# A change to a kernel

A Trainium2 kernel in raw Bass. Each change is traced through the code before it is run; then its result is given, and at the end why.

## The inputs

From the reference program:

~~~python
D_MODEL = 1024
BATCH = 1
SEQ = 512
DEPTH = 1
DEC_BATCH = 8
DEC_SEQ = 1
PAST_LEN = 4096
PAGE_SIZE = 128
D_A = D_MODEL
D_B = D_MODEL
N_MEM = 256
N_XHEADS = 4
D_XHEAD = D_MODEL // N_XHEADS
D_X = N_XHEADS * D_XHEAD
N_BRANCH = 3
K_A = 3
K_B = 31
D_FF = -(-8 * D_MODEL // (3 * 256)) * 256
SPLIT_SIZES = (D_A, D_A, D_A, D_B, D_B, D_X, N_BRANCH * D_MODEL)
D_IN = sum(SPLIT_SIZES)
EPS = 1e-6
kernel_name = "gated_branch_conv_xattn_decoder_step"
_drawn_inputs = setup_inputs
def setup_inputs(seed: int = 0) -> dict:
    key = jax.random.key(seed)
    ks = jax.random.split(key, 32)
    f32 = jnp.float32
    def nrm(k, shape, scale):
        return jax.random.normal(k, shape, f32) * scale
    def gain(k, shape):
        return 1.0 + 0.05 * jax.random.normal(k, shape, f32)
    L = DEPTH
    return {
        "x_prompt": nrm(ks[0], (BATCH, SEQ, D_MODEL), 1.0),
        "x_sample": nrm(ks[1], (DEC_BATCH, DEC_SEQ, D_MODEL), 1.0),
        "mem_prompt": nrm(ks[2], (BATCH, N_MEM, D_MODEL), 1.0),
        "cache_mem_k": nrm(ks[3], (L, DEC_BATCH, N_MEM, N_XHEADS, D_XHEAD), 1.0),
        "cache_mem_v": nrm(ks[4], (L, DEC_BATCH, N_MEM, N_XHEADS, D_XHEAD), 1.0),
        "state_conv_a": nrm(ks[5], (L, DEC_BATCH, K_A - 1, D_A), 1.0),
        "state_conv_b": nrm(ks[6], (L, DEC_BATCH, K_B - 1, D_B), 1.0),
        "norm_mix": gain(ks[7], (L, D_MODEL)),
        "w_in": nrm(ks[8], (L, D_MODEL, D_IN), D_MODEL ** -0.5),
        "b_gate": nrm(ks[9], (L, N_BRANCH * D_MODEL), 0.1),
        "conv_a_w": nrm(ks[10], (L, K_A, D_A), K_A ** -0.5),
        "w_out_a": nrm(ks[11], (L, D_A, D_MODEL), D_A ** -0.5),
        "conv_b_w": nrm(ks[12], (L, K_B, D_B), K_B ** -0.5),
        "conv_b_bias": nrm(ks[13], (L, D_B), 0.1),
        "ln_b_g": gain(ks[14], (L, D_B)),
        "ln_b_b": nrm(ks[15], (L, D_B), 0.1),
        "w_out_b": nrm(ks[16], (L, D_B, D_MODEL), D_B ** -0.5),
        "norm_mem": gain(ks[17], (L, D_MODEL)),
        "w_k": nrm(ks[18], (L, D_MODEL, N_XHEADS, D_XHEAD), D_MODEL ** -0.5),
        "w_v": nrm(ks[19], (L, D_MODEL, N_XHEADS, D_XHEAD), D_MODEL ** -0.5),
        "w_out_x": nrm(ks[20], (L, D_X, D_MODEL), D_X ** -0.5),
        "w_o": nrm(ks[21], (L, D_MODEL, D_MODEL), D_MODEL ** -0.5),
        "norm_ffn": gain(ks[22], (L, D_MODEL)),
        "w_ff_gate": nrm(ks[23], (L, D_MODEL, D_FF), D_MODEL ** -0.5),
        "w_ff_up": nrm(ks[24], (L, D_MODEL, D_FF), D_MODEL ** -0.5),
        "w_ff_down": nrm(ks[25], (L, D_FF, D_MODEL), D_FF ** -0.5),
        "norm_final": gain(ks[26], (D_MODEL,)),
    }
def setup_inputs(seed=0):
    import zlib
    import numpy as np
    out = dict(_drawn_inputs(seed))
    spreads = {}
    factors = {'ln_b_g': 3.178}
    for name, (base, spread) in spreads.items():
        noise = np.random.default_rng([zlib.crc32(name.encode()), seed]).standard_normal(out[name].shape)
        drawn = base * np.exp(spread * noise) if base else spread * noise
        out[name] = __import__('jax').numpy.asarray(drawn.astype(out[name].dtype))
    for name, factor in factors.items():
        out[name] = (out[name] * factor).astype(out[name].dtype)
    return out
~~~

## The kernel

This version passes the check below. Parts that the changes do not touch are left out, as marked.

~~~python
import itertools
from contextlib import ExitStack
import numpy as np
import concourse.bass as bass
from concourse import mybir
P = 128
D = 1024
KT = D // P
TP, TS = 512, 8
TOK = TP + TS
HALF = TOK // 2
N_MEM, NH, DH = 256, 4, 256
K_A, K_B = 3, 31
D_FF = 2816
FT = D_FF // P
CW = 256
HK = KT // 2
EPS = 1e-6
BATCHES = ((0, 2), (2, 4), (4, 7))
PAD = K_B - 1
SLOT = PAD + TOK
SG = 2 + TOK
MA = 16
WARM = 16
COL_AB, COL_AC, COL_AX, COL_BV, COL_BG, COL_Q, COL_GATE = (n * D for n in range(7))
BR_A, BR_B, BR_X = range(3)
(R_CB, R_MIX, R_BG, R_CA, R_CBIAS, R_LNG, R_LNB, R_FFN, R_MEM, R_ALL) = (
    0, 31, 32, 35, 38, 39, 40, 41, 42, 43)
PAR = R_MEM * KT
C_KV, C_B, C_Q, C_CX, C_X, C_BA, C_A, C_GB, C_OB, C_WO, C_F, C_D, C_END = (
    0, 8, 16, 20, 28, 36, 40, 48, 52, 56, 60, 82, 94)
C_DMA = C_B + 2
def number_uses():
    T, n = {}, 0
    def use(name, count=1):
        nonlocal n
        T[name] = n
        n += count
# ... lines 39 to 86 left out
def decoder_step(nc, x_prompt, x_sample, mem_prompt, cache_mem_k, cache_mem_v, state_conv_a,
# ... lines 88 to 92 left out
    ALU, ACT, AX = mybir.AluOpType, mybir.ActivationFunctionType, mybir.AxisListType
    T = number_uses()
    def chunks(w):
        return w.rearrange("(k p) n -> p k n", p=P)
# ... lines 97 to 100 left out
    wfg, wfu, wfd = (chunks(w[0]) for w in (w_ff_gate, w_ff_up, w_ff_down))
    kcache, vcache = (c[0].rearrange("s m h e -> (s m) (h e)").rearrange("(p a) c -> p a c", a=MA)
                      for c in (cache_mem_k, cache_mem_v))
    kout, vout = (o[0, 0].rearrange("m h e -> m (h e)").rearrange("(t p) c -> p t c", p=P)
# ... lines 105 to 108 left out
    sc_dram = nc.dram_tensor("sc_scratch", [NH, P, MA], f32).ap()
    p_dram = nc.dram_tensor("p_scratch", [NH, P, MA], f32).ap()
    SB_ROWS = TS * PAD // 2
    base = -(-nc.sbuf_base // 32) * 32
    used = {}
    def align(off):
        return -(-off // 32) * 32
    def at(name, shape, dt, off):
        size = 4 * int(np.prod(shape[1:]))
        used[name] = off + size
        return nc.alloc_sbuf_tensor_at(name, shape, dt, offset=base + off)
    CH_B = KT * CW * 4
    o_raw, o_wh, o_wl = 0, 2 * CH_B, 4 * CH_B
    o_bh = 6 * CH_B
    ACTV = KT * TOK
    BIG = 3 * ACTV
    o_bl = o_bh + 4 * BIG
    o_ub = o_bl + 4 * BIG
    o_mg = align(o_ub + 4 * (KT + 1) * SLOT)
    o_h = o_mg + 4 * ACTV
    o_sm = o_h + 4 * ACTV
    w_raw = at("w_raw", [P, 2, KT, CW], f32, o_raw)
    w_h = at("w_h", [P, 2, KT, CW], f32r, o_wh)
    w_l = at("w_l", [P, 2, KT, CW], f32r, o_wl)
    big_h = at("big_h", [P, BIG], f32r, o_bh)
    big_l = at("big_l", [P, BIG], f32r, o_bl)
    def part(big, n, words=ACTV, inner=TOK, skip=0):
        return big[:, n * ACTV + skip:n * ACTV + skip + words].rearrange("p (k t) -> p k t", t=inner)
    xn = [part(b, 0) for b in (big_h, big_l)]
    br = [part(b, 1) for b in (big_h, big_l)]
    zb = [part(b, 2) for b in (big_h, big_l)]
    mn = [part(b, 1, KT * N_MEM, N_MEM) for b in (big_h, big_l)]
    kT = [part(b, 2, KT * N_MEM, N_MEM) for b in (big_h, big_l)]
    vM = [part(b, 2, 2 * D, D, KT * N_MEM) for b in (big_h, big_l)]
    mid = [b[:, 0:FT * TOK].rearrange("p (k t) -> p k t", t=TOK) for b in (big_h, big_l)]
    mid_f = [b[:, 0:FT * TOK] for b in (big_h, big_l)]
    o_p2h, o_p2l = o_bh + 8 * ACTV, o_bl + 8 * ACTV
    x_st = at("x_st", [P, 4, D], f32, o_bh)
    xT = at("xT", [P, KT, TOK], f32, o_bl)
    nrm_2 = at("nrm_2", [P, KT, P], f32, o_p2h)
    xs_st = at("xs_st", [TS, D], f32, o_ub)
    hsum = at("hsum", [P, TOK], f32, o_p2l + 4 * D)
    tail = 4 * FT * TOK
    rms = at("rms", [P, TOK], f32, o_bh + tail)
    sgf = at("sgf", [P, 2, TOK], f32, o_bl + tail)
    ubyb = at("ubyb", [P, KT + 1, SLOT], f32, o_ub)
    merged = at("merged", [P, KT, TOK], f32, o_mg)
    yA = at("yA", [P, KT, TOK], f32, o_h)
    sgB = at("sgB", [P, KT, TOK], f32, o_h)
    h_sb = at("h_sb", [P, KT, TOK], f32, o_h)
    stage = [at(f"stage{n}", [P, D], f32, o_ub + 4 * D * n if n < 8 else o_h + 4 * D * (n - 6))
             for n in range(10)]
    par = at("par", [P, 3, P], f32, o_h)
    kv_f = at("kv_f", [P, 2, 2, CW], f32, o_h + 4 * D)
    gm_row = at("gm_row", [KT, P], f32, o_h + 8 * D)
    q_hl = [at(f"q_{n}", [P, 2, TOK], f32r, o_h + 8 * TOK * i) for i, n in enumerate("hl")]
    pt_hl = [at(f"pt_{n}", [P, 2, TP], f32r, o_h + 16 * TOK + 8 * TP * i) for i, n in enumerate("hl")]
    k_st = at("k_st", [P, MA, DH], f32, o_mg)
    v_st = [at("v_st0", [P, MA, DH], f32, o_mg), at("v_st1", [P, MA, DH], f32, o_p2h)]
    o_acc = at("o_acc", [P, 2, 2, DH], f32, o_p2l)
    ln_sum = at("ln_sum", [P, TOK], f32, o_p2l)
    uao = at("uao", [TS + 2, D], f32, o_p2h)
    hg = [at(f"hg_{n}", [P, KT, TOK], f32r, o_ub + 4 * ACTV * i) for i, n in enumerate("hl")]
    y_st = at("y_st", [P, 4, D], f32, o_ub)
    ys_st = at("ys_st", [TS, D], f32, o_ub + 16 * D)
    gfin = at("gfin", [P, D], f32, o_ub + 20 * D)
    junk = at("junk", [P, D], f32, o_ub + 24 * D)
    o = o_sm
    sg = at("sg", [P, 2, SG], f32, o)
    p_f = at("p_f", [P, 4, N_MEM], f32, o)
    nrm_t = at("nrm_t", [P, KT, P], f32, o)
    ubo = at("ubo", [PAD + TS, D], f32, o)
    o = align(o + 8 * SG)
    qrep = at("qrep", [P, 2, DH], f32, o)
    p32 = at("p32", [NH * TS, N_MEM], f32, o)
    o += 8 * DH
    ident = at("ident", [P, P], f32, o)
    o += 4 * P
    prm = at("prm", [P, R_ALL, KT], f32, o)
    o += 4 * KT * R_ALL
    ysb = at("ysb", [P, KT, TS], f32, o)
    o += 4 * KT * TS
    ysa = at("ysa", [P, KT, TS], f32, o)
    o += 4 * KT * TS
    ua_tail = at("ua_tail", [P, KT, TS + 2], f32, o)
    o += 4 * KT * (TS + 2)
    sc = at("sc", [P, NH, MA], f32, o)
    o += 256
    pT = at("pT", [P, NH, MA], f32, o)
    o += 256
    sel = at("sel", [P, TS], f32, o)
    o += 32
# ... lines 201 to 206 left out
    mx32, nb32, rsum32, rrec32 = (st[0:NH * TS, 32 + n:33 + n] for n in range(4))
    ssy, rfin, t_ = st[:, 36:51], st[:, 51:56], st[:, 56:64]
    assert base + o <= nc.sbuf_usable_end, (base + o, nc.sbuf_usable_end)
    junk_norm = at("junk_norm", [P, D], f32, o_bh + 4 * (ACTV + KT * N_MEM))
    def flat(t):
        return t[:, :, :].rearrange("p a b -> p (a b)")
    prm_f, ubyb_f, merged_f, yA_f = flat(prm), flat(ubyb), flat(merged), flat(yA)
    def param(tile, row):
        if isinstance(tile, int):
            return prm[:, row, tile:tile + 1]
        return prm_f[:, bass.ds(tile + row * KT, 1)]
    ctx = ExitStack()
    with ctx:
        acc = [ctx.enter_context(nc.psum_tensor(f"acc{n}", [P, 2, 512], f32)) for n in range(4)]
        def sem(name):
            return ctx.enter_context(nc.semaphore(name))
        acc_done = sem("acc_done")
        acc_read = sem("acc_read")
# ... lines 225 to 234 left out
        const_made = sem("const_made")
        ident_made = sem("ident_made")
        stats_clear = sem("stats_clear")
        table_loaded = sem("table_loaded")
        refined = sem("refined")
        sumsq = sem("sumsq")
        meansq = sem("meansq")
        rootsq = sem("rootsq")
        row_scaled = sem("row_scaled")
        nrm_hi = sem("nrm_hi")
        nrm_lo = sem("nrm_lo")
        kv_hi = sem("kv_hi")
        mv_hi = sem("mv_hi")
        kv_lo = sem("kv_lo")
        kv_stored = [sem("kv_stored0"), sem("kv_stored1")]
        state_sum = sem("state_sum")
        pads = sem("pads")
        b_sig = sem("b_sig")
        ubo_stored = sem("ubo_stored")
        q_hi = sem("q_hi")
        at_hi = sem("at_hi")
        at_exp = sem("at_exp")
        at_max = sem("at_max")
        at_step = sem("at_step")
        k_loaded = [sem("k_loaded0"), sem("k_loaded1")]
        v_loaded = [[sem(f"v_loaded{h}{n}") for n in range(2)] for h in range(2)]
        k_used = sem("k_used")
        sel_made = sem("sel_made")
        sc_out = sem("sc_out")
        sc_rows = sem("sc_rows")
        p_out = sem("p_out")
        p_cols = sem("p_cols")
        v_step = sem("v_step")
        ss_max = sem("ss_max")
        ss_exp = sem("ss_exp")
        ss_step = sem("ss_step")
        cv_step = sem("cv_step")
        cs_step = sem("cs_step")
        c_copied = sem("c_copied")
        u_used = sem("u_used")
        ca_step = sem("ca_step")
# ... lines 276 to 314 left out
        def halves(use):
            return acc[use % 4][:, :, 0:HALF]
        def turn(c):
            if isinstance(c, int):
                return (c - C_DMA) // 2 + 1
            i, per_pass, offset = c
            return i * (per_pass // 2) + ((offset - C_DMA) // 2 + 1)
        def ob(n):
            return T[f"ob{n // 2}"] + n % 2
        z_tmp = [ubyb[:, KT, 0:TOK], sg[:, 0, 0:TOK]]
        def two(ap):
            return ap.rearrange("p (h t) -> p h t", h=2)
        def f(ap):
            return ap.bitcast(f32)
        @block.sync
        def _(sp):
            def load(c, slot, src, col, k0=0, kn=KT):
                if isinstance(c, int) and c < C_DMA + 2:
                    if c >= 2:
                        sp.wait_ge(w_sub, 2 * c - 2)
                else:
                    sp.wait_ge(w_rest[slot], turn(c) * 16 - 16)
                sp.dma_start(w_raw[:, slot, 0:kn, :], src[:, k0:k0 + kn, bass.ds(col, CW)]) \
                    .then_inc(w_loaded[slot], 16)
            def rows(n, src):
                count = src.shape[0]
                sp.dma_start(stage[n][0:count, :], src).then_inc(row_in[n], 16)
            def x_rows(n):
                rows(2 + n, x_prompt[0, n * P:(n + 1) * P, :])
# ... lines 344 to 362 left out
            def pairs(c0, bodies, sources):
                with sp.Fori(0, bodies) as i:
                    for j in range(4):
                        src, col = sources[j % 2]
                        load((i, 4, c0 + j), j % 2, src, i * (2 * CW) + (col + (j // 2) * CW))
# ... lines 368 to 382 left out
            for j in range(4):
                load(C_WO + j, j % 2, wo, j * CW)
            sp.dma_start(conv_b_sample[0, :, 0:PAD - 1, :], state_conv_b[0, :, 1:PAD, :]).then_inc(stored, 16)
            sp.dma_start(conv_a_sample[0, :, 0:1, :], state_conv_a[0, :, 1:2, :]).then_inc(stored, 16)
            with sp.Fori(0, FT // 2) as i:
# ... lines 388 to 393 left out
            for s in range(2):
                sp.wait_ge(kv_stored[s], 16 * 4)
            sp.wait_ge(ubo_stored, 32)
            sp.wait_ge(uao_stored, 32)
            sp.wait_ge(y_out, 16 * 5)
        @block.gpsimd
        def _(pool):
# ... lines 401 to 409 left out
            nc.gpsimd.affine_select(out=sel[:, :], in_=sel[:, :], compare_op=ALU.is_ge, fill=0.0, base=0,
                                    pattern=[[-MA, TS]], channel_multiplier=1).then_inc(sel_made, 1)
            pool.wait_ge(sel_made, 2)
            nc.gpsimd.affine_select(out=sel[:, :], in_=sel[:, :], compare_op=ALU.is_ge, fill=0.0, base=MA - 1,
                                    pattern=[[MA, TS]], channel_multiplier=-1).then_inc(sel_made, 1)
            for c in range(C_DMA):
                if c >= 2:
# ... lines 417 to 428 left out
        def _(act):
            def done(use):
                act.wait_ge(acc_done, use + 1)
            def hi_part(slot):
                for s in range(2):
                    ks = slice(s * HK, (s + 1) * HK)
                    nc.scalar.activation(w_h[:, slot, ks, :], w_raw[:, slot, ks, :], ACT.Copy).then_inc(w_hi, 1)
            def negative(slot):
                nc.scalar.activation(w_l[:, slot, :, :], w_raw[:, slot, :, :], ACT.Copy, scale=-1.0).then_inc(w_neg, 1)
            def split(c, slot, last_use=None):
                act.wait_ge(w_loaded[slot], (c // 2 + 1) * 16)
                if c >= 2:
                    act.wait_ge(hi_used, c - 1)
                hi_part(slot)
                if c >= C_DMA:
                    done(last_use)
                    negative(slot)
            def split_in_loop(i, per_body, c0, j, last_use):
                act.wait_ge(w_loaded[j % 2], i * (8 * per_body) + 16 * ((c0 + j) // 2 + 1))
                act.wait_ge(hi_used, i * per_body + (c0 + j - 1))
                hi_part(j % 2)
                done(last_use)
                negative(j % 2)
            act.wait_ge(stats_clear, 1)
            nc.scalar.activation(rfin[:, 0:1], rfin[:, 0:1], ACT.Sqrt).then_inc(table_loaded, 1)
            act.dma_start(gm_row[:, :], norm_mem.rearrange("a (k p) -> (a k) p", p=P)).then_inc(gm_in, 16)
            def parameters(w, row, count, first=0):
                src = w.rearrange("r (t p) -> (r t) p", p=P)
                a = row * KT + first
                act.dma_start(par[a % P:a % P + count, a // P, :], src[first:first + count, :]).then_inc(prow_in, 16)
# ... lines 459 to 464 left out
            def squares(n, rows):
                act.wait_ge(row_in[n], 16)
                act.wait_ge(sumsq, n)
                nc.scalar.activation(junk_norm[0:rows, :], stage[n][0:rows, :], ACT.Square,
                                     accum_out=ss[0:rows, n:n + 1]).then_inc(sumsq, 1)
            def norm_tile(use, dst, cols, rows, src=nrm_t):
                act.wait_ge(acc_read, use + 1)
                nc.scalar.activation(dst[:, :, cols], src[:, :, 0:rows], ACT.Copy).then_inc(nrm_hi, 1)
# ... lines 473 to 481 left out
            def root(batch, a, b):
                act.wait_ge(meansq, batch + 1)
                nc.scalar.activation(rs_[:, a:b], ss[:, a:b], ACT.Sqrt).then_inc(rootsq, 1)
# ... lines 485 to 511 left out
            def load_k(h, u):
                act.dma_start(k_st[:, u * TS:(u + 1) * TS, :], kcache[:, u * TS:(u + 1) * TS, h * DH:(h + 1) * DH]) \
                    .then_inc(k_loaded[u], 16)
            act.wait_ge(state_sum, 3)
            for p in range(4):
                u0 = T["b"] + 4 * p
                split(C_B + 2 * p + 1, 1, u0 - 1)
                for j in range(2):
                    done(u0 + j)
                    act.wait_ge(acc_read, u0)
                    nc.scalar.activation(two(sg[:, j, 2:SG]), halves(u0 + j), ACT.Sigmoid).then_inc(b_sig, 1)
                split(C_B + 2 * p + 2, 0, u0 + 1)
                if p >= 2:
                    load_k(0, p - 2)
            def probs_t(h):
                use = T[f"pt{h}"]
                done(use)
                nc.scalar.activation(pt_hl[0][:, :, :], acc[use % 4][:, :, :], ACT.Copy).then_inc(at_hi, 1)
            def out_t(h):
                use = T[f"o{h}"]
                done(use)
                nc.scalar.activation(br[0][:, 2 * h:2 * h + 2, 0:TP], acc[use % 4][:, :, :], ACT.Copy) \
                    .then_inc(at_hi, 1)
            for s in range(2):
                act.wait_ge(kv_stored[s], 16 * 4)
            def q_part(h, j):
                use = T[f"q{h}{j}"]
                done(use)
                if h and j == 0:
                    done(T[f"s{h - 1}"])
                nc.scalar.activation(two(q_hl[0][:, j, :]), halves(use), ACT.Copy).then_inc(q_hi, 1)
            for h in range(NH):
                split(C_Q + h + 1, (h + 1) % 2, T["b"] + 15 if h == 0 else T[f"q{h - 1}1"])
                q_part(h, 0)
                if h:
                    probs_t(h - 1)
                q_part(h, 1)
                if h == 0:
                    act.wait_ge(acc_read, T["btail"] + 1)
                    act.dma_start(conv_b_prompt[0, 0], ubo[0:PAD, :]).then_inc(ubo_stored, 16)
                    act.dma_start(conv_b_sample[0, :, PAD - 1, :], ubo[PAD:PAD + TS, :]).then_inc(ubo_stored, 16)
                if h:
                    out_t(h - 1)
                    if h > 1:
                        act.wait_ge(k_used, 2 * h - 2)
                        load_k(h - 1, 1)
                    act.wait_ge(k_used, 2 * h - 1)
                    load_k(h, 0)
                use = T[f"s{h}"]
                done(use)
                if h == 0:
                    act.wait_ge(ubo_stored, 32)
                act.wait_ge(at_max, h + 1)
                for t in range(4):
                    nc.scalar.activation(p_f[:, t, :], acc[use % 4][:, t // 2, (t % 2) * N_MEM:(t % 2 + 1) * N_MEM],
                                         ACT.Exp, bias=nb[:, t:t + 1], scale=DH ** -0.5,
                                         accum_out=rsum[:, t:t + 1]).then_inc(at_exp, 1)
            def load_v(h):
                for n in range(2):
                    act.dma_start(v_st[h % 2][:, n * TS:(n + 1) * TS, :],
                                  vcache[:, n * TS:(n + 1) * TS, h * DH:(h + 1) * DH]).then_inc(v_loaded[h % 2][n], 16)
            def c_copy(n, use):
                done(use)
                nc.scalar.activation(two(sg[:, n, 2:SG]), halves(use), ACT.Copy).then_inc(c_copied, 1)
            def sample_out(h):
                use = T[f"so{h}"]
                done(use)
                nc.scalar.activation(br[0][:, 2 * h:2 * h + 2, TP:TOK],
                                     acc[use % 4][:, 0, 0:2 * TS].rearrange("p (e s) -> p e s", e=2),
                                     ACT.Copy).then_inc(v_hi, 1)
            split(C_CX + 1, 1, T["q31"])
            probs_t(3)
# ... lines 584 to 591 left out
            act.wait_ge(sc_out, 16)
            act.dma_start(p32[:, :], sc_dram.rearrange("h (s q) a -> (h s) (q a)", q=MA)).then_inc(sc_rows, 16)
            load_v(0)
            act.wait_ge(ss_max, 1)
            nc.scalar.activation(p32[:, :], p32[:, :], ACT.Exp, bias=nb32, scale=DH ** -0.5,
                                 accum_out=rsum32).then_inc(ss_exp, 1)
            act.wait_ge(ss_step, 3)
            act.dma_start(p_dram.rearrange("h (s q) a -> (h s) (q a)", q=MA), p32[:, :]).then_inc(p_out, 16)
            act.wait_ge(p_out, 16)
            act.dma_start(pT[:, :, :], p_dram.rearrange("h p a -> p h a")).then_inc(p_cols, 16)
            load_v(1)
            for q in range(2, 8):
# ... lines 604 to 610 left out
                if q in (4, 5):
                    act.wait_ge(v_step, MA * (q - 3))
                    load_v(q - 2)
            for h in (2, 3):
                sample_out(h)
            def gate_stage(t0, c0, row, sig):
                with act.Fori(0, 2) as i:
                    for p in range(2):
                        u0 = i * 8 + (t0 + 4 * p)
                        split_in_loop(i, 4, c0, 2 * p + 1, u0 - 1)
                        for j in range(2):
                            done(u0 + j)
                            act.wait_ge(acc_read, u0)
                            nc.scalar.activation(two(sg[:, j, 2:SG]), halves(t0 + 4 * p + j), ACT.Sigmoid,
                                                 bias=param(i * 4 + (2 * p + j), row)).then_inc(sig, 1)
                        split_in_loop(i, 4, c0, 2 * p + 2, u0 + 1)
# ... lines 627 to 637 left out
            def gate_b(n, use):
                if n == 2:
                    split(C_GB + n // 2 + 1, (n // 2 + 1) % 2, use - 1)
                done(use)
                if n == 0:
                    act.wait_ge(ba_lo, KT)
                nc.scalar.activation(two(sgB[:, n, :]), halves(use), ACT.Sigmoid,
                                     bias=param(n, R_BG + BR_B)).then_inc(gb_sig, 1)
            def ln_square(k):
                act.wait_ge(ln_sub, k + 1)
                if k >= 2:
                    act.wait_ge(ln_acc, k - 1)
                nc.scalar.activation(sg[:, k % 2, 0:TOK], ubyb[:, k, 0:TOK], ACT.Square).then_inc(ln_sq, 1)
            def z_sigmoid(k):
                act.wait_ge(z_aff, k + 1)
                if k >= 2:
                    act.wait_ge(z_f, k - 1)
                nc.scalar.activation(z_tmp[k % 2], ubyb[:, k, 0:TOK], ACT.Sigmoid, bias=param(k, R_LNB)) \
                    .then_inc(z_sig, 1)
            def z_hi_part(k):
                act.wait_ge(z_f, k + 1)
                if k == 0:
                    act.wait_ge(uao_stored, 32)
                nc.scalar.activation(zb[0][:, k, :], ubyb[:, k, 0:TOK], ACT.Copy).then_inc(z_hi, 1)
# ... lines 662 to 718 left out
            def split_next(i, j, last_use):
                split_in_loop(i, 2, C_F, j, last_use)
# ... lines 721 to 724 left out
            act.wait_ge(acc_read, T["d0"])
            act.dma_start(gfin[:, :], norm_final.rearrange("(a d) -> a d", a=1).broadcast_to([P, D])) \
                .then_inc(g_in, 16)
            for c in range(C_D + 1, C_END):
# ... lines 729 to 741 left out
            for part_n, (a, b, read) in enumerate(y_cols):
# ... lines 743 to 751 left out
                if part_n == 0:
                    nc.scalar.activation(t_[:, 0:1], t_[:, 1:2], ACT.Sqrt).then_inc(table_loaded, 1)
            act.wait_ge(y_step, 2)
            nc.scalar.activation(rfin[:, :], ssy[:, 0:5], ACT.Sqrt).then_inc(y_root, 1)
            for t in range(5):
                act.wait_ge(y_step, 3 + t)
# ... lines 758 to 762 left out
        def _(dve):
            V = nc.vector
            def done(use):
                dve.wait_ge(acc_done, use + 1)
            dve.wait_ge(stats_clear, 1)
            steps = 0
            def step(ins):
                nonlocal steps
                ins.then_inc(refined, 1)
                steps += 1
                dve.wait_ge(refined, steps)
            def refine(v, root, t, r):
                step(V.reciprocal(r, root))
                step(V.tensor_tensor(t, r, r, ALU.mult))
                step(V.tensor_tensor(t, t, v, ALU.mult))
                step(V.tensor_scalar(t, t, -0.5, 1.5, ALU.mult, ALU.add))
                step(V.tensor_tensor(r, r, t, ALU.mult))
            def norm_rows(batch, a, b):
                dve.wait_ge(sumsq, b)
                V.tensor_scalar(ss[:, a:b], ss[:, a:b], 1.0 / D, EPS, ALU.mult, ALU.add).then_inc(meansq, 1)
                dve.wait_ge(meansq, batch + 1)
                dve.wait_ge(rootsq, batch + 1)
                refine(ss[:, a:b], rs_[:, a:b], t_[:, a:b], rs_[:, a:b])
                for n in range(max(a, 2), b):
                    rows = TS if n == 6 else P
                    V.tensor_scalar(stage[n][0:rows, :], stage[n][0:rows, :], rs_[0:rows, n:n + 1], None,
                                    ALU.mult).then_inc(row_scaled, 1)
            def blocks(use, rows):
                return acc[use % 4][:, :, :].rearrange("p b (k r) -> p (b k) r", r=P)[:, :, 0:rows]
# ... lines 792 to 795 left out
            def norm_gain(use, gain_row, rows, buf):
                done(use)
                V.tensor_tensor(buf[:, :, 0:rows], blocks(use, rows),
                                prm[:, gain_row, :].rearrange("p (k r) -> p k r", r=1)
                                .broadcast_to([P, KT, rows]),
                                ALU.mult).then_inc(acc_read, 1)
            def norm_lo(dst, cols, rows, buf):
                nonlocal lo_count
                lo_count += 1
                dve.wait_ge(nrm_hi, lo_count)
                V.tensor_tensor(dst[1][:, :, cols], buf[:, :, 0:rows], f(dst[0][:, :, cols]),
                                ALU.subtract).then_inc(nrm_lo, 1)
# ... lines 808 to 818 left out
            def prep(c):
# ... lines 820 to 827 left out
                done(use)
                taps, row, samples = (PAD, R_CB, TS // 2) if c < 7 else (K_A - 1, R_CA, TS)
                prod = nrm_t[:, :, 0:samples * taps].rearrange("p k (s j) -> p k s j", j=taps)
                w = prm[:, row:row + taps, :].rearrange("p (s j) k -> p k s j", s=1) \
                    .broadcast_to([P, KT, samples, taps])
                if c > 5:
                    dve.wait_ge(state_sum, c - 5)
# ... lines 835 to 872 left out
            V.tensor_tensor(ysb[:, :, :], ysb[:, :, :],
                            prm[:, R_CBIAS, :].rearrange("p (k r) -> p k r", r=1).broadcast_to([P, KT, TS]), ALU.add).then_inc(state_sum, 1)
            V.memset(ubyb[:, 1:KT + 1, 0:PAD], 0.0).then_inc(pads, 1)
            def conv(tile, steps):
                y = ubyb_f[:, bass.ds(tile * SLOT, TP)]
                for k in steps:
                    if not isinstance(tile, int) or tile or k:
                        dve.wait_ge(cv_step, tile * K_B + min(k, K_B))
                    if k == K_B:
                        V.scalar_tensor_tensor(
                            ubyb_f[:, bass.ds(tile * SLOT + TP, TS)], ubyb_f[:, bass.ds(tile * SLOT + (SLOT + PAD + TP), TS)],
                            param(tile, R_CB + K_B - 1), flat(ysb)[:, bass.ds(tile * TS, TS)], ALU.mult, ALU.add) \
                            .then_inc(cs_step, 1)
                        continue
                    u = ubyb_f[:, bass.ds(tile * SLOT + (SLOT + k), TP)]
                    w = param(tile, R_CB + k)
                    if k == 0:
                        ins = V.tensor_scalar(y, u, w, param(tile, R_CBIAS), ALU.mult, ALU.add)
                    else:
                        ins = V.scalar_tensor_tensor(y, u, w, y, ALU.mult, ALU.add)
                    ins.then_inc(cv_step, 1)
            CV = K_B + 1
            Q4 = (range(0, 12), range(12, 16), range(16, 28), range(28, CV))
            dve.wait_ge(pads, 1)
            for i in range(2):
                for p in range(2):
# ... lines 899 to 908 left out
                    dve.wait_ge(b_sig, 4 * i + 2 * p + 2)
                    for j in range(2):
                        n = 4 * i + 2 * p + j
                        done(u0 + 2 + j)
                        V.tensor_tensor(two(ubyb[:, n + 1, PAD:SLOT]), halves(u0 + 2 + j), two(sg[:, j, 2:SG]),
                                        ALU.mult).then_inc(acc_read, 1 if j else 3)
            conv(1, range(29, K_B))
            dve.wait_ge(acc_read, T["b"] + 16)
            hi_count = 0
            def lo_part(use, dst, src, release=1):
                nonlocal hi_count
                hi_count += 1
                done(use)
                dve.wait_ge(at_hi, hi_count)
                ins = V.tensor_tensor(dst[1], src, f(dst[0]), ALU.subtract)
                if release:
                    ins.then_inc(acc_read, release)
            def q_lo(h, j):
                use = T[f"q{h}{j}"]
                done(use)
                dve.wait_ge(q_hi, 2 * h + j + 1)
                if h >= 2 and j == 0:
                    dve.wait_ge(k_used, 2 * h - 2)
                V.tensor_copy(qrep[:, h % 2, j * P:(j + 1) * P].rearrange("p (s a) -> p s a", a=MA),
                              acc[use % 4][:, 1, HALF - TS:HALF].rearrange("p (s a) -> p s a", a=1)
                              .broadcast_to([P, TS, MA]))
                V.tensor_tensor(two(q_hl[1][:, j, :]), halves(use), two(f(q_hl[0][:, j, :])),
                                ALU.subtract).then_inc(acc_read, 1)
            def probs_lo(h, release=1):
                use = T[f"pt{h}"]
                lo_part(use, [q[:, :, :] for q in pt_hl], acc[use % 4][:, :, :], release)
            def out_lo(h, release=1):
                use = T[f"o{h}"]
                lo_part(use, [b[:, 2 * h:2 * h + 2, 0:TP] for b in br], acc[use % 4][:, :, :], release)
            def query_rows(h):
                use = T[f"qr{h}"]
                done(use)
                V.tensor_copy(qrep[:, h % 2, :], acc[use % 4][:, 0, 0:DH]).then_inc(acc_read, 1)
            def sample_scores(h, u):
                dve.wait_ge(k_loaded[u], 16 * (h + 1))
                dve.wait_ge(acc_read, T[f"qr{h}"] + 1)
                for a in range(u * TS, (u + 1) * TS):
                    ins = V.scalar_tensor_tensor(k_st[:, a, :], k_st[:, a, :], 1.0, qrep[:, h % 2, :],
                                                 ALU.mult, ALU.mult, accum_out=sc[:, h, a:a + 1])
                ins.then_inc(k_used, 1)
            def score_max(h):
                use = T[f"s{h}"]
                done(use)
                scores = acc[use % 4][:, :, :].rearrange("p b (t m) -> p (b t) m", m=N_MEM)
                V.reduce_max(mx[:, :], scores, AX.X).then_inc(at_step, 1)
                dve.wait_ge(at_step, 2 * h + 1)
                V.tensor_scalar(nb[:, :], mx[:, :], -(DH ** -0.5), None, ALU.mult).then_inc(at_max, 1)
            def normalise(h, release):
                dve.wait_ge(at_exp, 4 * h + 4)
                V.reciprocal(rrec[:, :], rsum[:, :]).then_inc(at_step, 1)
                dve.wait_ge(at_step, 2 * h + 2)
                V.tensor_tensor(p_f[:, :, :], p_f[:, :, :],
                                rrec[:, :].rearrange("p (t m) -> p t m", m=1).broadcast_to([P, 4, N_MEM]),
                                ALU.mult).then_inc(acc_read, release)
            taps = (0, 14, 19, 24, 29)
            for h in range(NH):
                if h == 0:
                    conv(2, range(0, 3))
                q_lo(h, 0)
                if h:
                    probs_lo(h - 1)
                conv(2, range(taps[h], taps[h] + 3) if h else range(3, 8))
                q_lo(h, 1)
                if h == 0:
                    done(T["btail"])
                    V.tensor_copy(ubo[:, :].rearrange("p (b c) -> p b c", b=2),
                                  acc[T["btail"] % 4][0:PAD + TS, :, :]).then_inc(acc_read, 1)
                    conv(0, [K_B])
                    conv(1, [K_B])
                if h:
                    out_lo(h - 1)
                    sample_scores(h - 1, 0)
                query_rows(h)
                score_max(h)
                conv(2, range(taps[h] + 3, taps[h + 1]) if h else range(8, 11))
                normalise(h, 1)
                if h:
                    sample_scores(h - 1, 1)
                if h == 0:
                    conv(2, range(11, taps[1]))
            dve.wait_ge(c_copied, 1)
            probs_lo(3, 2)
            sample_scores(3, 0)
            dve.wait_ge(c_copied, 2)
            out_lo(3, 2)
            sample_scores(3, 1)
            V.memset(sg[:, :, 0:2], 0.0).then_inc(u_used, 1)
            conv(2, range(taps[NH], CV - 1))
            dve.wait_ge(sc_rows, 16)
            V.reduce_max(mx32, p32[:, :], AX.X).then_inc(ss_step, 1)
            dve.wait_ge(ss_step, 1)
            V.tensor_scalar(nb32, mx32, -(DH ** -0.5), None, ALU.mult).then_inc(ss_max, 1)
            conv(2, [K_B])
            dve.wait_ge(ss_exp, 1)
# ... lines 1008 to 1010 left out
            def sample_sum(h):
                dve.wait_ge(p_cols, 16)
                if h >= 2:
                    done(T[f"so{h - 2}"])
                for a in range(MA):
                    if a % TS == 0:
                        dve.wait_ge(v_loaded[h % 2][a // TS], 16 * (h // 2 + 1))
# ... lines 1018 to 1021 left out
                    else:
                        dve.wait_ge(v_step, MA * h + a - 1)
                        ins = V.scalar_tensor_tensor(o_, v, p, o_, ALU.mult, ALU.add)
                    ins.then_inc(v_step, 1)
            def sample_lo(h):
                use = T[f"so{h}"]
                done(use)
                dve.wait_ge(v_hi, h + 1)
                cols = slice(TP, TOK)
                V.tensor_tensor(br[1][:, 2 * h:2 * h + 2, cols],
                                acc[use % 4][:, 0, 0:2 * TS].rearrange("p (e s) -> p e s", e=2),
                                f(br[0][:, 2 * h:2 * h + 2, cols]), ALU.subtract).then_inc(acc_read, 1)
# ... lines 1034 to 1077 left out
            def ba_lo_part(n):
                dve.wait_ge(ba_hi, n + 1)
                V.tensor_tensor(br[1][:, n, :], yA[:, n, :], f(br[0][:, n, :]), ALU.subtract).then_inc(ba_lo, 1)
# ... lines 1081 to 1117 left out
            def gates_read(n):
                dve.wait_ge(gb_sig, n + 2)
                V.memset(mx[:, n // 2:n // 2 + 1], 0.0).then_inc(acc_read, 2)
# ... lines 1121 to 1137 left out
            def affine(k):
                V.scalar_tensor_tensor(ubyb[:, k, 0:TOK], ubyb[:, k, 0:TOK], param(k, R_LNG), sg[:, 1, 0:TOK],
                                       ALU.mult, ALU.mult).then_inc(z_aff, 1)
            def z_lo_part(k):
                dve.wait_ge(z_hi, k + 1)
                V.tensor_tensor(zb[1][:, k, :], ubyb[:, k, 0:TOK], f(zb[0][:, k, :]), ALU.subtract) \
                    .then_inc(z_lo, 1)
# ... lines 1145 to 1157 left out
            def m_lo_part(n):
                dve.wait_ge(m_hi, n + 1)
                V.tensor_tensor(br[1][:, n, :], merged[:, n, :], f(br[0][:, n, :]), ALU.subtract).then_inc(m_lo, 1)
            def x_copy(n):
                use = T[f"xt{n // 2}"] + n % 2
                done(use)
                V.tensor_copy(xT[:, n, 0:TP], acc[use % 4][:, 0, :])
                V.tensor_copy(xT[:, n, TP:TOK], acc[use % 4][:, 1, 0:TS]).then_inc(acc_read, 1)
# ... lines 1166 to 1178 left out
            def h_parts(n):
                dve.wait_ge(h_hi, n + 1)
                V.scalar_tensor_tensor(hg[1][:, n, :], h_sb[:, n, :], param(n, R_FFN), f(hg[0][:, n, :]),
                                       ALU.mult, ALU.subtract).then_inc(g_lo, 1)
                dve.wait_ge(h_sq, n + 1)
                if n == 0:
                    V.tensor_copy(hsum[:, :], sg[:, 0, 0:TOK]).then_inc(h_sum, 1)
                else:
                    dve.wait_ge(h_sum, n)
                    V.tensor_tensor(hsum[:, :], hsum[:, :], sg[:, n % 2, 0:TOK], ALU.add).then_inc(h_sum, 1)
# ... lines 1189 to 1226 left out
            def rows_out(p):
                for j in range(2):
                    use = T[f"y{p}"] + j
                    cols = slice((2 * p + j) * P, (2 * p + j + 1) * P)
                    done(use)
                    V.tensor_copy(y_st[:, :, cols], acc[use % 4][:, 0, :].rearrange("p (t c) -> p t c", c=P))
                    V.tensor_copy(ys_st[:, cols], acc[use % 4][0:TS, 1, 0:P]).then_inc(acc_read, 1)
# ... lines 1234 to 1241 left out
            dve.wait_ge(y_sq, 15)
            V.tensor_reduce(rfin[:, :], ssy.rearrange("p (c t) -> p t c", c=3), AX.X, ALU.add).then_inc(y_step, 1)
            dve.wait_ge(y_step, 1)
            V.tensor_scalar(ssy[:, 0:5], rfin[:, :], 1.0 / D, EPS, ALU.mult, ALU.add).then_inc(y_step, 1)
            dve.wait_ge(y_step, 2)
            dve.wait_ge(y_root, 1)
            refine(ssy[:, 0:5], rfin[:, :], ssy[:, 5:10], rfin[:, :])
            dve.wait_ge(g_in, 16)
            for t in range(5):
                rows = P if t < 4 else TS
                y = y_st[:, t, :] if t < 4 else ys_st[:, :]
                V.scalar_tensor_tensor(y, y, rfin[0:rows, t:t + 1], gfin[0:rows, :], ALU.mult, ALU.mult) \
                    .then_inc(y_step, 1)
        @block.tensor
        def _(pe):
            M = nc.tensor
            def free(use):
                if not isinstance(use, int) or use >= 4:
                    pe.wait_ge(acc_read, use - 3)
            def flip(out, src):
                rows = src.shape[0]
                return M.transpose(out, src, ident[0:rows, 0:rows])
            def flip8(use, src, rows):
                for k in range(KT):
                    last = flip(acc[use % 4][:, k // 4, (k % 4) * P:(k % 4) * P + rows], src[0:rows, k * P:(k + 1) * P])
                last.then_inc(acc_done, 1)
            def flip8_back(use, src, cols, count):
                for k in range(KT):
                    last = flip(acc[use % 4][0:count, k // 4, (k % 4) * P:(k % 4 + 1) * P], src(k)[:, cols])
                last.then_inc(acc_done, 1)
# ... lines 1272 to 1298 left out
            def tile(slot, j, use, x, c=None):
                last = tile_hi(slot, j, use, x, first_half=c if c is None else (lambda s: 2 * c + s + 1))
                if j:
                    last.then_inc(hi_used, 1)
                return tile_lo(slot, j, use, x, loaded=c)
            def chunk(c, slot, use, static, x, ready=None):
                def halves_of(s):
                    if isinstance(c, int):
                        return c * 2 + (s + 1)
                    return c[0] * (2 * c[1]) + (2 * c[2] + s + 1)
                for j in range(2):
                    free(use + j)
                    last = tile_hi(slot, j, static + j, x, ready=None if j else ready,
                            first_half=None if j else halves_of)
                last.then_inc(hi_used, 1)
                for j in range(2):
                    tile_lo(slot, j, static + j, x, loaded=None if j else c).then_inc(acc_done, 1)
# ... lines 1316 to 1323 left out
            def prep(c):
                use = T[f"prep{c}"]
                free(use)
                if c < 5:
                    pe.wait_ge(row_scaled, c + 1)
                else:
                    pe.wait_ge(row_in[c + 2], 16)
                flip8(use, stage[c + 2], (P, P, P, P, TS, SB_ROWS, SB_ROWS, 2 * TS)[c])
# ... lines 1332 to 1372 left out
            def pairs(t0, c0, xs, ready=None):
                with pe.Fori(0, 2) as i:
                    for j in range(4):
                        if j == 1 and ready is not None:
                            pe.wait_ge(*ready)
                        chunk((i, 4, c0 + j), j % 2, i * 8 + (t0 + 2 * j), t0 + 2 * j, xs[j % 2])
            for j in range(8):
                chunk(C_B + j, j % 2, T["b"] + 2 * j, T["b"] + 2 * j, xn)
            def q_tile(h, j):
                use = T[f"q{h}{j}"]
                free(use)
                tile(h % 2, j, use, xn, c=None if j else C_Q + h).then_inc(acc_done, 1)
            def probs_t(h):
                use = T[f"pt{h}"]
                free(use)
                pe.wait_ge(acc_read, T[f"s{h}"] + 1)
                for t in range(4):
                    for m in range(2):
                        last = flip(acc[use % 4][:, m, t * P:(t + 1) * P], p_f[:, t, m * P:(m + 1) * P])
                last.then_inc(acc_done, 1)
            def query_rows(h):
                use = T[f"qr{h}"]
                free(use)
                pe.wait_ge(acc_read, T[f"q{h}1"] + 1)
                for j in range(2):
                    last = M.matmul(acc[use % 4][:, 0, j * P:(j + 1) * P],
                                    qrep[:, h % 2, j * P:(j + 1) * P], ident[:, :], start=True, stop=True)
                last.then_inc(acc_done, 1)
            def out_t(h):
                use = T[f"o{h}"]
                free(use)
                if h == 0:
                    pe.wait_ge(kv_lo, 4)
                pe.wait_ge(acc_read, T[f"pt{h}"] + 1)
                for e in range(2):
                    for m in range(2):
                        cols = slice(h * DH + e * P, h * DH + (e + 1) * P)
                        for n, (v, p) in enumerate(((0, 0), (0, 1), (1, 0))):
                            last = M.matmul(acc[use % 4][:, e, :], vM[v][:, m, cols], pt_hl[p][:, m, :],
                                            start=m == 0 and n == 0, stop=m == 1 and n == 2)
                last.then_inc(acc_done, 1)
            for h in range(NH):
                q_tile(h, 0)
                if h:
                    probs_t(h - 1)
                q_tile(h, 1)
                if h == 0:
                    use = T["btail"]
                    free(use)
                    pe.wait_ge(acc_read, T["b"] + 16)
                    flip8_back(use, lambda k: ubyb[:, k + 1, :], slice(SLOT - TS - PAD, SLOT), PAD + TS)
                if h:
                    out_t(h - 1)
                query_rows(h)
                use = T[f"s{h}"]
                free(use)
                for t in range(4):
                    for e in range(2):
                        for n, (q, k) in enumerate(((0, 0), (0, 1), (1, 0))):
                            last = M.matmul(acc[use % 4][:, t // 2, (t % 2) * N_MEM:(t % 2 + 1) * N_MEM],
                                            q_hl[q][:, e, t * P:(t + 1) * P], kT[k][:, 2 * h + e, :],
                                            start=e == 0 and n == 0, stop=e == 1 and n == 2)
                last.then_inc(acc_done, 1)
            free(T["c0"])
            tile(0, 0, T["c0"], xn, c=C_CX).then_inc(acc_done, 1)
            probs_t(3)
            free(T["c1"])
            tile(0, 1, T["c1"], xn).then_inc(acc_done, 1)
            out_t(3)
            def sample_out(h):
                use = T[f"so{h}"]
                free(use)
                pe.wait_ge(v_step, MA * (h + 1))
                for e in range(2):
                    for n in range(2):
                        last = M.matmul(acc[use % 4][:, 0, e * TS:(e + 1) * TS], o_acc[:, h % 2, n, e * P:(e + 1) * P],
                                        sel[:, :], start=n == 0, stop=n == 1)
                last.then_inc(acc_done, 1)
# ... lines 1451 to 1464 left out
            def mean(use, src):
                free(use)
                for b in range(2):
                    last = M.matmul(acc[use % 4][:, b, 0:HALF], ones[:, 0:1].broadcast_to([P, P]),
                                    src[:, b * HALF:(b + 1) * HALF], start=True, stop=True)
                last.then_inc(acc_done, 1)
# ... lines 1471 to 1499 left out
            def rows_out(p):
                for j in range(2):
                    use, n = T[f"y{p}"] + j, 2 * p + j
                    free(use)
                    pe.wait_ge(acc_read, T[f"d{p}"] + j + 1)
                    for t in range(4):
                        flip(acc[use % 4][:, 0, t * P:(t + 1) * P], h_sb[:, n, t * P:(t + 1) * P])
                    flip(acc[use % 4][0:TS, 1, 0:P], h_sb[:, n, TP:TOK]).then_inc(acc_done, 1)
# ... lines 1508 to 1514 left out
                    def halves_of(s, c=c):
                        return 2 * c + s + 1
# ... lines 1517 to 1532 left out
_INS = ["x_prompt", "x_sample", "mem_prompt", "cache_mem_k", "cache_mem_v", "state_conv_a",
# ... lines 1534 to 1536 left out
_OUTS = [(1, TP, D), (TS, 1, D), (1, 1, N_MEM, NH, DH), (1, 1, N_MEM, NH, DH), (1, 1, K_A - 1, D),
         (1, 1, K_B - 1, D), (1, TS, K_A - 1, D), (1, TS, K_B - 1, D)]
def kernel(**inputs):
# ... lines 1540 to 1545 left out
    for name in _INS:
        a = _np.ascontiguousarray(inputs[name])
        arrays[f"in_{name}_dram"] = a
        args.append(nc.dram_tensor(f"in_{name}_dram", a.shape, _mybir.dt.from_np(a.dtype), kind="ExternalInput").ap())
    for i, shape in enumerate(_OUTS):
        args.append(nc.dram_tensor(f"out_{i}_dram", shape, _mybir.dt.float32, kind="ExternalOutput").ap())
# ... lines 1552 to 1555 left out
~~~

## The check

Each version is built for the chip and then run in the instruction-level simulator with its race detector on. The run must end, and the outputs must be finite and agree with the reference within bounds. A version can fail by a data race, a semaphore race, a deadlock, NaN or inf, wrong values, a read of memory that it has not written, or a refusal by the build. The simulator fills memory that was never written with NaN and refuses most reads of bytes that still belong to an earlier tile. The race detector takes semaphore waits and drains, with what follows from them, as order. Queue order serves between TensorE's matmuls and transposes, except in the row-tile case below; on another engine it does not order a compute instruction's write after an earlier compute instruction's read, whatever the distance. It also counts as data races, when nothing orders them, two engines on one PSUM bank and 32-partition quadrant, reads included; two matmuls from different row tiles of one tiling mode into one bank and quadrant; and two Pool instructions in which different Q7 cores both read or both write the same 16 partitions, the cores being counted from each operand's start partition. A wait on an engine's compute instruction covers its earlier compute instructions. Most reads of SBUF or PSUM bytes last written under another tensor's name are refused, padding included.

## Change 1, to the kernel above

~~~diff
--- before.py
+++ after.py
@@ -142,6 +142,7 @@
     vM = [part(b, 2, 2 * D, D, KT * N_MEM) for b in (big_h, big_l)]
     mid = [b[:, 0:FT * TOK].rearrange("p (k t) -> p k t", t=TOK) for b in (big_h, big_l)]
     mid_f = [b[:, 0:FT * TOK] for b in (big_h, big_l)]
+    ubo = at("ubo", [PAD + TS, D], f32, o_bh + 4 * (ACTV + 6 * TOK))
     o_p2h, o_p2l = o_bh + 8 * ACTV, o_bl + 8 * ACTV
     x_st = at("x_st", [P, 4, D], f32, o_bh)
     xT = at("xT", [P, KT, TOK], f32, o_bl)
@@ -177,7 +178,6 @@
     sg = at("sg", [P, 2, SG], f32, o)
     p_f = at("p_f", [P, 4, N_MEM], f32, o)
     nrm_t = at("nrm_t", [P, KT, P], f32, o)
-    ubo = at("ubo", [PAD + TS, D], f32, o)
     o = align(o + 8 * SG)
     qrep = at("qrep", [P, 2, DH], f32, o)
     p32 = at("p32", [NH * TS, N_MEM], f32, o)
@@ -252,6 +252,7 @@
         b_sig = sem("b_sig")
         ubo_stored = sem("ubo_stored")
         q_hi = sem("q_hi")
+        q_rep = sem("q_rep")
         at_hi = sem("at_hi")
         at_exp = sem("at_exp")
         at_max = sem("at_max")
@@ -530,6 +531,8 @@
             def out_t(h):
                 use = T[f"o{h}"]
                 done(use)
+                if h == 3:
+                    act.wait_ge(ubo_stored, 32)
                 nc.scalar.activation(br[0][:, 2 * h:2 * h + 2, 0:TP], acc[use % 4][:, :, :], ACT.Copy) \
                     .then_inc(at_hi, 1)
             for s in range(2):
@@ -550,6 +553,7 @@
                     act.wait_ge(acc_read, T["btail"] + 1)
                     act.dma_start(conv_b_prompt[0, 0], ubo[0:PAD, :]).then_inc(ubo_stored, 16)
                     act.dma_start(conv_b_sample[0, :, PAD - 1, :], ubo[PAD:PAD + TS, :]).then_inc(ubo_stored, 16)
+                    nc.scalar.activation(rfin[:, 1:2], rfin[:, 1:2], ACT.Exp).then_inc(table_loaded, 1)
                 if h:
                     out_t(h - 1)
                     if h > 1:
@@ -559,8 +563,6 @@
                     load_k(h, 0)
                 use = T[f"s{h}"]
                 done(use)
-                if h == 0:
-                    act.wait_ge(ubo_stored, 32)
                 act.wait_ge(at_max, h + 1)
                 for t in range(4):
                     nc.scalar.activation(p_f[:, t, :], acc[use % 4][:, t // 2, (t % 2) * N_MEM:(t % 2 + 1) * N_MEM],
@@ -931,7 +933,7 @@
                     dve.wait_ge(k_used, 2 * h - 2)
                 V.tensor_copy(qrep[:, h % 2, j * P:(j + 1) * P].rearrange("p (s a) -> p s a", a=MA),
                               acc[use % 4][:, 1, HALF - TS:HALF].rearrange("p (s a) -> p s a", a=1)
-                              .broadcast_to([P, TS, MA]))
+                              .broadcast_to([P, TS, MA])).then_inc(q_rep, 1)
                 V.tensor_tensor(two(q_hl[1][:, j, :]), halves(use), two(f(q_hl[0][:, j, :])),
                                 ALU.subtract).then_inc(acc_read, 1)
             def probs_lo(h, release=1):
@@ -981,10 +983,10 @@
                     conv(0, [K_B])
                     conv(1, [K_B])
                 if h:
+                    sample_scores(h - 1, 0)
                     out_lo(h - 1)
-                    sample_scores(h - 1, 0)
+                score_max(h)
                 query_rows(h)
-                score_max(h)
                 conv(2, range(taps[h] + 3, taps[h + 1]) if h else range(8, 11))
                 normalise(h, 1)
                 if h:
@@ -1393,7 +1395,7 @@
             def query_rows(h):
                 use = T[f"qr{h}"]
                 free(use)
-                pe.wait_ge(acc_read, T[f"q{h}1"] + 1)
+                pe.wait_ge(q_rep, 2 * h + 2)
                 for j in range(2):
                     last = M.matmul(acc[use % 4][:, 0, j * P:(j + 1) * P],
                                     qrep[:, h % 2, j * P:(j + 1) * P], ident[:, :], start=True, stop=True)
@@ -1426,6 +1428,7 @@
                 query_rows(h)
                 use = T[f"s{h}"]
                 free(use)
+                pe.wait_ge(acc_read, T[f"q{h}1"] + 1)
                 for t in range(4):
                     for e in range(2):
                         for n, (q, k) in enumerate(((0, 0), (0, 1), (1, 0))):
~~~

### Trace

1. Hunks in order.
- `ubo` moves to `o_bh + 4 * (ACTV + 6 * TOK)`, inside `big_h`, and leaves `o_sm`.
- New semaphore `q_rep`.
- ScalarE `out_t(3)` waits `ubo_stored` 32.
- ScalarE dummy Exp on `rfin[:, 1:2]` at h = 0, increments `table_loaded`.
- The `ubo_stored` wait before the head-0 Exp is removed.
- VectorE `qrep` copy increments `q_rep`.
- VectorE order: `sample_scores(h-1, 0)` before `out_lo(h-1)`; `score_max(h)` before `query_rows(h)`.
- TensorE `query_rows` waits `q_rep` 2h+2; the `acc_read` wait on `q{h}1` moves before the score matmuls.

2. Placement. ACTV = 8·520 = 4160 words; `ubo` covers words 7280 to 8304 of `big_h`, byte offset 49152 + 29120 = 78272, a multiple of 32. `br[0]` chunks 6 and 7 span words 7280 to 8320; `zb`/`kT` start at 8320, untouched. `junk_norm` covers 6208 to 7232 and `mn` 4160 to 6208, both below. Of the printed `br[0]` writers, `out_t(3)` hits chunks 6:8 and now waits `ubo_stored` 32, both DMAs complete. `sample_out(3)` follows it on ScalarE. `out_lo(3)` reads `br[0]` columns 0:TP after `at_hi`, bytes rewritten under `big_h`. The DMAs read `ubo` after `acc_read` ≥ btail+1, written under that name. Closed.

3. Removed wait. It guarded `p_f` against the `ubo` stores at `o_sm`. `ubo` no longer lies there. `p_f` still overlays `sg`, last read by VectorE in the b stage; ScalarE waits `at_max` ≥ 1, a later VectorE instruction, which covers those reads.

4. Dummy Exp. SBUF fp32 is legal on ScalarE. ScalarE waited `stats_clear` before the Sqrt on `rfin[:, 0:1]`, a different column. Whether that clear covers column 1 is in lines left out. The next printed writer is `tensor_reduce(rfin...)` behind `y_sq` 15; its incrementing lines are left out. No wait on `table_loaded` is printed.

5. `q_rep` counts: two per head, so 2h+2 is 2, 4, 6, 8, one incrementing engine. `qrep` is written by those copies, so the `qr` matmul reads it in order. The scores read `q_hl[1]`, still behind `acc_read` ≥ q{h}1+1. `qr` writes a different `acc` than `q{h}1`, given `free`. No fault here.

6. Use numbering. `number_uses` is left out, but `acc_done` rises by 1 per TensorE use and `done(use)` waits use+1, so numbers follow TensorE order. h = 0: q00 = n, q01 = n+1, btail = n+2, qr0 = n+3, s0 = n+4. h = 1: q10 = n+5, pt0 = n+6, q11 = n+7, o0 = n+8, qr1 = n+9, s1 = n+10. Last head: qr3 = n+21, s3 = n+22.

7. `acc_read` on VectorE, new order, h = 0: q_lo(0,0) → n+1, q_lo(0,1) → n+2, btail copy → n+3. `score_max(0)` adds nothing and waits `done(s0)`; TensorE needs `free` ≥ n+1 and ≥ n+2, both met. `query_rows(0)` → n+4, `normalise(0, 1)` → n+5. The increments keep their meaning: qr+1 still comes from the copy. h = 1: `sample_scores(0, 0)` needs `acc_read` ≥ n+4, met, and `k_loaded[0]` 16 from the earlier `load_k(0, 0)`. `k_used` → 1, `out_lo(0)` → n+9. ScalarE issues `out_t(h-1)` before waiting `k_used` 2h-1, so no cycle. At h = 2 `sample_scores(1, 0)` needs `load_k(1, 0)`, issued in ScalarE trip 1. No deadlock.

8. Does swapping `score_max` and `query_rows` expose anything? Banks: qr0 in `acc[(n+3)%4]`, s0 in `acc[n%4]`; ScalarE's Exp reads the latter while VectorE's copy reads the former, different tensors. `free(s0)` needs n+1, which covers q00 readers through `q_hi`. The copy `V.tensor_copy(qrep[:, h % 2, :], acc...)` overwrites `qrep`: TensorE's read is covered by `done(qr)`. But it also overwrites VectorE's own earlier writes in `q_lo`; TensorE waited `q_rep` on those before `qr`, so `done` covers them. The reuse of `qrep[h%2]` at h ≥ 2 waits `k_used` 2h-2, unchanged.

9. Exp start. ScalarE waits `at_max` h+1, formerly implying `query_rows(h)` done. The Exp writes `p_f` (4096 bytes at `o_sm`) and `rsum`; `qrep` starts at align(8·522 = 4176) = 4192, beyond it. TensorE's `probs_t(h-1)` read of `p_f` precedes s{h}, covered by `done`. `nb` rewrite at h ≥ 1 follows `normalise(h-1)`, which waited `at_exp`. `mx` rewrite: its reader `tensor_scalar` incremented `at_max`, ScalarE waited on it, then `at_exp` returns to VectorE. Ordered.

10. VectorE `ubo` write against earlier accesses to words 7280 to 8304: no printed line touches them before head 3, so nothing conflicts.

11. Weighing. No traced place gives a certain fault. The riskiest new access is `out_t(3)` writing `br[0]` chunks 6:8 over `ubo` while the stores read it, closed by `act.wait_ge(ubo_stored, 32)`. The dummy Exp depends on a clear that is left out. The version is expected to pass.

Verdict before the run: it passes the check (chance of passing: 77 in 100).

### Result

The version passed the check. It also gave the right result on a Trainium2 chip.

## Why change 1 passed

A near version failed with a data race:

~~~text
PsumBankConflict: PSUM bank conflict (core 0): Activation READ(acc0) and the earlier DVE READ(acc0) both use PSUM bank 1, partitions 0-31, and nothing orders them: the earlier instruction is DVE instruction #147 and engine Activation is only synchronized with DVE instructions through #140.
Prior Instruction I-1903 : DVE TensorCopy wait:S[acc_done]>=41 out=[dt.float32@qrep_99_set:[[512, 128], [1, 128]]] in=[dt.float32@acc0_set+764:[[1024, 128], [1, 8], [0, 16]]]  update:S[q_rep]++1
[cut]
~~~

From that version to this one:

~~~diff
--- before.py
+++ after.py
@@ -929,4 +929,5 @@
                 use = T[f"q{h}{j}"]
                 done(use)
+                dve.wait_ge(q_hi, 2 * h + j + 1)
                 if h >= 2 and j == 0:
                     dve.wait_ge(k_used, 2 * h - 2)
@@ -934,5 +935,4 @@
                               acc[use % 4][:, 1, HALF - TS:HALF].rearrange("p (s a) -> p s a", a=1)
                               .broadcast_to([P, TS, MA])).then_inc(q_rep, 1)
-                dve.wait_ge(q_hi, 2 * h + j + 1)
                 V.tensor_tensor(two(q_hl[1][:, j, :]), halves(use), two(f(q_hl[0][:, j, :])),
                                 ALU.subtract).then_inc(acc_read, 1)
~~~

The near version shows a weak spot in `q_lo`, where the change adds `.then_inc(q_rep, 1)` to the `qrep` copy. ScalarE's `q_part` reads `halves(use)`, which spans both banks of the `acc` tile. The `qrep` copy reads `acc[use % 4][:, 1, HALF - TS:HALF]` after the same `done(use)`.

The rule comes from the check and from the Trainium skill page "PSUM — Partial Sum Buffer": two engines on one bank and quadrant collide, reads included.

In the near version `dve.wait_ge(q_hi, 2 * h + j + 1)` stood below the copy, so nothing ordered the two reads. The message names I-1903, the copy that updates `q_rep`; its offset 764 is 512 + 260 − 8, in the tile's second bank, reported as bank 1. The ScalarE reader of `acc0` is not named; it is likely the Copy in `q_part`.

In this version the wait stands above the copy, as in the kernel before the change. `q_hi` rises when ScalarE's read completes, and only then does VectorE read the bank.

The moved `ubo`, words 7280 to 8304 of `big_h`, is kept apart from `out_t(3)` by `act.wait_ge(ubo_stored, 32)`; no run of a version without that wait is shown.

The trace in hindsight. The pass was reached without examining the risk the near version exposes: step 5 counted `q_rep` but never paired the copy's PSUM read with `q_part`, nor named the `q_hi` wait. Steps 2, 7 and 8 closed the `ubo` overlay, the deadlock and the qr/s banks.



Step 4 rested on the left-out clear of `rfin`, step 6 inferred `number_uses`, and step 10 spoke of printed lines alone. The result settles these three: the check found no unwritten read, miscount or conflict.

To carry over. When an edit adds an increment to, or shifts a wait around, a VectorE instruction that reads PSUM, list the other engines reading that bank after the same `done(use)` and confirm that the wait on their completion stands above the first such read, or that they themselves wait for VectorE's read before theirs, as ScalarE's Exp does with `at_max`.
